# Semaphore counting in the expert (MoE) pair loop: three semaphores start from one, and their waits are renumbered to match

A Trainium2 kernel in raw Bass, reviewed for correctness before it was run.

## The reference

~~~python
import jax, jax.numpy as jnp
from jax import lax
import numpy as np
D_MODEL = 1024
BATCH = 1
SEQ = 256
DEPTH = 1
DEC_BATCH = 8
DEC_SEQ = 1
PAST_LEN = 2048
PAGE_SIZE = 128
N_MEM = 256
SB_HEADS = 8
SB_HEAD_DIM = 64
SB_WIDTH = SB_HEADS * SB_HEAD_DIM
SB_BLOCK = 128
SB_SCALE = SB_HEAD_DIM ** -0.5
SB_BIAS_INIT = -6.0
MEM_HEADS = 4
MEM_HEAD_DIM = 128
MEM_WIDTH = MEM_HEADS * MEM_HEAD_DIM
MEM_SCALE = MEM_HEAD_DIM ** -0.5
RW_HEADS = 8
RW_HEAD_DIM = 64
RW_WIDTH = RW_HEADS * RW_HEAD_DIM
DECAY_LORA = 64
AAA_LORA = 64
GATE_LORA = 128
RW_SPLITS = (RW_WIDTH, RW_WIDTH, RW_WIDTH, DECAY_LORA, AAA_LORA, GATE_LORA)
RW_SHIFT_WIDTH = sum(RW_SPLITS)
RW_GN_EPS = 64e-5
N_EXPERTS = 32
TOP_K = 4
D_FF = D_MODEL
SWIGLU_ALPHA = 1.702
SWIGLU_LIMIT = 7.0
MOE_BLOCK = 128
DN_ALPHA = (2 * DEPTH) ** 0.25
DN_BETA = (8 * DEPTH) ** -0.25
LN_EPS = 1e-5
IN_SPLITS = (SB_WIDTH, SB_WIDTH, SB_WIDTH, MEM_WIDTH, RW_SHIFT_WIDTH, D_MODEL, D_MODEL, D_MODEL)
IN_WIDTH = sum(IN_SPLITS)
kernel_name = 'stickbreak_rwkv7_memxattn_moe_deepnorm_step'
def _split(x, sizes):
    return jnp.split(x, np.cumsum(sizes)[:-1].tolist(), axis=-1)
def _layer_norm(x, g, b):
    xf = x.astype(jnp.float32)
    mu = xf.mean(-1, keepdims=True)
    var = jnp.square(xf - mu).mean(-1, keepdims=True)
    return ((xf - mu) * lax.rsqrt(var + LN_EPS) * g + b).astype(x.dtype)
def _sb_logits(q, k, bias):
    z = jnp.einsum('bqhd,bkhd->bhqk', q, k, preferred_element_type=jnp.float32) * SB_SCALE
    return z + bias.astype(jnp.float32)[None, :, None, None]
def _sb_weights(z, causal):
    log_keep = jnp.where(causal, jax.nn.log_sigmoid(-z), 0.0)
    log_survive = lax.cumsum(log_keep, axis=z.ndim - 1, reverse=True) - log_keep
    return jnp.where(causal, jnp.exp(jax.nn.log_sigmoid(z) + log_survive), 0.0)
def _sb_prompt(q, k, v, bias):
    b, s = q.shape[:2]
    n_blk = s // SB_BLOCK
    q_blocks = jnp.moveaxis(q.reshape(b, n_blk, SB_BLOCK, SB_HEADS, SB_HEAD_DIM), 1, 0)
    k_pos = jnp.arange(s)
    def one_block(args):
        q_blk, blk = args
        q_pos = blk * SB_BLOCK + jnp.arange(SB_BLOCK)
        w = _sb_weights(_sb_logits(q_blk, k, bias), k_pos[None, :] < q_pos[:, None])
        return jnp.einsum('bhqk,bkhd->bqhd', w.astype(v.dtype), v)
    o = lax.map(one_block, (q_blocks, jnp.arange(n_blk)))
    return jnp.moveaxis(o, 0, 1).reshape(b, s, SB_WIDTH)
def _sb_sample(q, k_new, v_new, bias, k_pool, v_pool, layer, page_table):
    b, s = q.shape[:2]
    past = page_table.shape[1] * PAGE_SIZE
    k_past = k_pool[layer][page_table].reshape(b, past, SB_HEADS, SB_HEAD_DIM)
    v_past = v_pool[layer][page_table].reshape(b, past, SB_HEADS, SB_HEAD_DIM)
    z = jnp.concatenate([_sb_logits(q, k_past, bias), _sb_logits(q, k_new, bias)], axis=-1)
    q_pos = past + jnp.arange(s)
    k_pos = jnp.arange(past + s)
    w = _sb_weights(z, k_pos[None, :] < q_pos[:, None])
    o = (jnp.einsum('bhqk,bkhd->bqhd', w[..., :past].astype(v_past.dtype), v_past)
         + jnp.einsum('bhqk,bkhd->bqhd', w[..., past:].astype(v_new.dtype), v_new))
    return o.reshape(b, s, SB_WIDTH).astype(q.dtype)
def _mem_attend(q, mem_k, mem_v):
    s = jnp.einsum('bshd,bmhd->bhsm', q, mem_k, preferred_element_type=jnp.float32) * MEM_SCALE
    p = jax.nn.softmax(s, axis=-1)
    return jnp.einsum('bhsm,bmhd->bshd', p.astype(mem_v.dtype), mem_v)
def _rwkv7(p_rw, shift0, wkv0, mu_rw, w_decay0, w_decay2, w_aaa0, w_aaa2, w_gate2,
           rw_k_k, rw_k_a, rw_r_k, rw_gn_g, rw_gn_b):
    f32 = jnp.float32
    b, s, _ = p_rw.shape
    prev = jnp.concatenate([shift0[:, None, :].astype(p_rw.dtype), p_rw[:, :-1]], axis=1)
    xs = p_rw + mu_rw * (prev - p_rw)
    r, k, v, w_lo, a_lo, g_lo = _split(xs, RW_SPLITS)
    w_raw = (w_decay0 + jnp.tanh(w_lo) @ w_decay2).astype(f32)
    decay = jnp.exp(-jnp.exp(-jax.nn.softplus(-w_raw) - 0.5))
    a = jax.nn.sigmoid((w_aaa0 + a_lo @ w_aaa2).astype(f32))
    g = jax.nn.sigmoid(g_lo) @ w_gate2
    heads = lambda t: t.reshape(b, s, RW_HEADS, RW_HEAD_DIM)
    kk = heads(k.astype(f32) * rw_k_k)
    kk = kk / jnp.maximum(jnp.sqrt(jnp.sum(kk * kk, axis=-1, keepdims=True)), 1e-12)
    k_mod = k.astype(f32) * (1.0 + (a - 1.0) * rw_k_a)
    rh, kh, vh, ah, dh = heads(r.astype(f32)), heads(k_mod), heads(v.astype(f32)), heads(a), heads(decay)
    def step(state, inp):
        r_t, d_t, k_t, v_t, kk_t, a_t = inp
        s_a = jnp.einsum('bhvk,bhk->bhv', state, -kk_t)
        state = (state * d_t[:, :, None, :] + s_a[..., None] * (kk_t * a_t)[:, :, None, :]
                 + v_t[..., None] * k_t[:, :, None, :])
        return state, jnp.einsum('bhvk,bhk->bhv', state, r_t)
    seq_first = lambda t: jnp.moveaxis(t, 1, 0)
    wkv, y = lax.scan(step, wkv0.astype(f32), (seq_first(rh), seq_first(dh), seq_first(kh),
                                               seq_first(vh), seq_first(kk), seq_first(ah)))
    y = jnp.moveaxis(y, 0, 1)
    mu = y.mean(-1, keepdims=True)
    var = jnp.square(y - mu).mean(-1, keepdims=True)
    y = ((y - mu) * lax.rsqrt(var + RW_GN_EPS)).reshape(b, s, RW_WIDTH) * rw_gn_g + rw_gn_b
    bonus = jnp.sum(rh * kh * rw_r_k, axis=-1, keepdims=True) * vh
    y = (y + bonus.reshape(b, s, RW_WIDTH)) * g
    return y.astype(p_rw.dtype), p_rw[:, -1], wkv
def _moe(x, w_router, b_router, w_gate_up, b_gate_up, w_down, b_down):
    lead = x.shape[:-1]
    xf = x.reshape(-1, D_MODEL)
    t = xf.shape[0]
    logits = jnp.dot(xf, w_router, preferred_element_type=jnp.float32) + b_router
    top_logit, top_e = lax.top_k(logits, TOP_K)
    top_p = jax.nn.softmax(top_logit, axis=-1)
    n_pairs = t * TOP_K
    n_blocks = -(-n_pairs // MOE_BLOCK) + N_EXPERTS
    pair_e = top_e.reshape(-1)
    order = jnp.argsort(pair_e)
    sorted_e = pair_e[order]
    sorted_tok = order // TOP_K
    counts = jnp.bincount(pair_e, length=N_EXPERTS)
    padded = (counts + MOE_BLOCK - 1) // MOE_BLOCK * MOE_BLOCK
    pad_end = jnp.cumsum(padded)
    rank = jnp.arange(n_pairs) - (jnp.cumsum(counts) - counts)[sorted_e]
    dest = (pad_end - padded)[sorted_e] + rank
    row_tok = jnp.zeros((n_blocks * MOE_BLOCK,), jnp.int32).at[dest].set(sorted_tok)
    row_w = jnp.zeros((n_blocks * MOE_BLOCK,), jnp.float32).at[dest].set(top_p.reshape(-1)[order])
    block_e = jnp.minimum(jnp.searchsorted(pad_end, jnp.arange(n_blocks) * MOE_BLOCK, side='right'),
                          N_EXPERTS - 1)
    xb = xf[row_tok].reshape(n_blocks, MOE_BLOCK, D_MODEL)
    def expert_block(args):
        xe, e = args
        gu = xe @ w_gate_up[e] + b_gate_up[e]
        glu = jnp.minimum(gu[:, ::2], SWIGLU_LIMIT)
        lin = jnp.clip(gu[:, 1::2], -SWIGLU_LIMIT, SWIGLU_LIMIT)
        h = glu * jax.nn.sigmoid(SWIGLU_ALPHA * glu) * (lin + 1.0)
        return h @ w_down[e] + b_down[e]
    yb = lax.map(expert_block, (xb, block_e)).reshape(-1, D_MODEL)
    y = jnp.zeros((t, D_MODEL), jnp.float32).at[row_tok].add(yb.astype(jnp.float32) * row_w[:, None])
    return y.astype(x.dtype).reshape(*lead, D_MODEL)
def _layer(x, sb_mix, mem_k, mem_v, shift0, wkv0, w_in, sb_bias, mu_rw, w_decay0, w_decay2, w_aaa0,
           w_aaa2, w_gate2, rw_k_k, rw_k_a, rw_r_k, rw_gn_g, rw_gn_b, w_sb_o, w_mem_o, w_rw_o, w_out,
           ln1_g, ln1_b, w_router, b_router, w_gate_up, b_gate_up, w_down, b_down, ln2_g, ln2_b):
    b, s, _ = x.shape
    q_sb, k_sb, v_sb, q_mem, p_rw, g_sb, g_mem, g_rw = _split(x @ w_in, IN_SPLITS)
    sb_heads = lambda t: t.reshape(b, s, SB_HEADS, SB_HEAD_DIM)
    k_sb, v_sb = sb_heads(k_sb), sb_heads(v_sb)
    o_sb = sb_mix(sb_heads(q_sb), k_sb, v_sb, sb_bias)
    o_mem = _mem_attend(q_mem.reshape(b, s, MEM_HEADS, MEM_HEAD_DIM), mem_k, mem_v).reshape(b, s, MEM_WIDTH)
    o_rw, shift, wkv = _rwkv7(p_rw, shift0, wkv0, mu_rw, w_decay0, w_decay2, w_aaa0, w_aaa2, w_gate2,
                              rw_k_k, rw_k_a, rw_r_k, rw_gn_g, rw_gn_b)
    merged = (jax.nn.sigmoid(g_sb) * (o_sb @ w_sb_o) + jax.nn.sigmoid(g_mem) * (o_mem @ w_mem_o)
              + jax.nn.sigmoid(g_rw) * (o_rw @ w_rw_o))
    h = _layer_norm(DN_ALPHA * x + merged @ w_out, ln1_g, ln1_b)
    y = _layer_norm(DN_ALPHA * h + _moe(h, w_router, b_router, w_gate_up, b_gate_up, w_down, b_down),
                    ln2_g, ln2_b)
    return y, k_sb, v_sb, shift, wkv
def setup_inputs(seed: int = 0) -> dict:
    key = jax.random.key(seed)
    keys = iter(jax.random.split(key, 48))
    def nrm(shape, scale):
        return scale * jax.random.normal(next(keys), shape, jnp.float32)
    n_pages = PAST_LEN // PAGE_SIZE
    n_used = DEC_BATCH * n_pages
    n_pool = n_used + max(n_used // 4, 1)
    page_table = jax.random.permutation(next(keys), n_pool)[:n_used].reshape(DEC_BATCH, n_pages).astype(jnp.int32)
    L = DEPTH
    decay_base = jnp.linspace(-6.0, -1.0, RW_WIDTH, dtype=jnp.float32)
    return {
        'x_prompt': nrm((BATCH, SEQ, D_MODEL), 1.0),
        'x_sample': nrm((DEC_BATCH, DEC_SEQ, D_MODEL), 1.0),
        'cache_sb_k': nrm((L, n_pool, PAGE_SIZE, SB_HEADS, SB_HEAD_DIM), 1.0),
        'cache_sb_v': nrm((L, n_pool, PAGE_SIZE, SB_HEADS, SB_HEAD_DIM), 1.0),
        'cache_mem_k': nrm((L, DEC_BATCH, N_MEM, MEM_HEADS, MEM_HEAD_DIM), 1.0),
        'cache_mem_v': nrm((L, DEC_BATCH, N_MEM, MEM_HEADS, MEM_HEAD_DIM), 1.0),
        'state_rw_shift': nrm((L, DEC_BATCH, RW_SHIFT_WIDTH), 1.0),
        'state_rw_wkv': nrm((L, DEC_BATCH, RW_HEADS, RW_HEAD_DIM, RW_HEAD_DIM), 1.0),
        'page_table': page_table,
        'mem_prompt': nrm((BATCH, N_MEM, D_MODEL), 1.0),
        'w_in': nrm((L, D_MODEL, IN_WIDTH), D_MODEL ** -0.5),
        'sb_bias': SB_BIAS_INIT + nrm((L, SB_HEADS), 0.1),
        'mu_rw': jax.random.uniform(next(keys), (L, RW_SHIFT_WIDTH), jnp.float32),
        'w_decay0': decay_base + nrm((L, RW_WIDTH), 0.1),
        'w_decay2': nrm((L, DECAY_LORA, RW_WIDTH), 0.1 * DECAY_LORA ** -0.5),
        'w_aaa0': nrm((L, RW_WIDTH), 0.5),
        'w_aaa2': nrm((L, AAA_LORA, RW_WIDTH), AAA_LORA ** -0.5),
        'w_gate2': nrm((L, GATE_LORA, RW_WIDTH), GATE_LORA ** -0.5),
        'rw_k_k': 0.85 + nrm((L, RW_WIDTH), 0.05),
        'rw_k_a': 1.0 + nrm((L, RW_WIDTH), 0.05),
        'rw_r_k': nrm((L, RW_HEADS, RW_HEAD_DIM), 0.1),
        'rw_gn_g': 1.0 + nrm((L, RW_WIDTH), 0.02),
        'rw_gn_b': nrm((L, RW_WIDTH), 0.02),
        'w_mem_kv': nrm((L, D_MODEL, 2 * MEM_WIDTH), D_MODEL ** -0.5),
        'w_sb_o': nrm((L, SB_WIDTH, D_MODEL), SB_WIDTH ** -0.5),
        'w_mem_o': nrm((L, MEM_WIDTH, D_MODEL), MEM_WIDTH ** -0.5),
        'w_rw_o': nrm((L, RW_WIDTH, D_MODEL), RW_WIDTH ** -0.5),
        'w_out': nrm((L, D_MODEL, D_MODEL), DN_BETA * D_MODEL ** -0.5),
        'ln1_g': 1.0 + nrm((L, D_MODEL), 0.02),
        'ln1_b': nrm((L, D_MODEL), 0.02),
        'w_router': nrm((L, D_MODEL, N_EXPERTS), D_MODEL ** -0.5),
        'b_router': nrm((L, N_EXPERTS), 0.01),
        'w_gate_up': nrm((L, N_EXPERTS, D_MODEL, 2 * D_FF), D_MODEL ** -0.5),
        'b_gate_up': nrm((L, N_EXPERTS, 2 * D_FF), 0.02),
        'w_down': nrm((L, N_EXPERTS, D_FF, D_MODEL), DN_BETA * D_FF ** -0.5),
        'b_down': nrm((L, N_EXPERTS, D_MODEL), 0.02),
        'ln2_g': 1.0 + nrm((L, D_MODEL), 0.02),
        'ln2_b': nrm((L, D_MODEL), 0.02),
    }
def reference(x_prompt, x_sample, cache_sb_k, cache_sb_v, cache_mem_k, cache_mem_v, state_rw_shift,
              state_rw_wkv, page_table, mem_prompt, w_in, sb_bias, mu_rw, w_decay0, w_decay2, w_aaa0,
              w_aaa2, w_gate2, rw_k_k, rw_k_a, rw_r_k, rw_gn_g, rw_gn_b, w_mem_kv, w_sb_o, w_mem_o,
              w_rw_o, w_out, ln1_g, ln1_b, w_router, b_router, w_gate_up, b_gate_up, w_down, b_down,
              ln2_g, ln2_b):
    layer_weights = (w_in, sb_bias, mu_rw, w_decay0, w_decay2, w_aaa0, w_aaa2, w_gate2, rw_k_k, rw_k_a,
                     rw_r_k, rw_gn_g, rw_gn_b, w_sb_o, w_mem_o, w_rw_o, w_out, ln1_g, ln1_b, w_router,
                     b_router, w_gate_up, b_gate_up, w_down, b_down, ln2_g, ln2_b)
    bp = x_prompt.shape[0]
    xp, xs = x_prompt, x_sample
    kp, vp, mkp, mvp, shp, wkp, ks, vs, shs, wks = ([] for _ in range(10))
    for l in range(DEPTH):
        lw = [p[l] for p in layer_weights]
        mem_k, mem_v = _split(mem_prompt @ w_mem_kv[l], (MEM_WIDTH, MEM_WIDTH))
        mem_k = mem_k.reshape(bp, N_MEM, MEM_HEADS, MEM_HEAD_DIM)
        mem_v = mem_v.reshape(bp, N_MEM, MEM_HEADS, MEM_HEAD_DIM)
        xp, k_p, v_p, sh_p, wkv_p = _layer(
            xp, _sb_prompt, mem_k, mem_v, jnp.zeros((bp, RW_SHIFT_WIDTH), xp.dtype),
            jnp.zeros((bp, RW_HEADS, RW_HEAD_DIM, RW_HEAD_DIM), jnp.float32), *lw)
        sb_past = lambda q, k, v, bias, l=l: _sb_sample(q, k, v, bias, cache_sb_k, cache_sb_v, l, page_table)
        xs, k_s, v_s, sh_s, wkv_s = _layer(
            xs, sb_past, cache_mem_k[l], cache_mem_v[l], state_rw_shift[l], state_rw_wkv[l], *lw)
        kp.append(k_p); vp.append(v_p); mkp.append(mem_k); mvp.append(mem_v)
        shp.append(sh_p); wkp.append(wkv_p)
        ks.append(k_s); vs.append(v_s); shs.append(sh_s); wks.append(wkv_s)
    y_prompt, y_sample = xp, xs
    sb_k_prompt, sb_v_prompt = jnp.stack(kp), jnp.stack(vp)
    mem_k_prompt, mem_v_prompt = jnp.stack(mkp), jnp.stack(mvp)
    rw_shift_prompt, rw_wkv_prompt = jnp.stack(shp), jnp.stack(wkp)
    sb_k_sample, sb_v_sample = jnp.stack(ks), jnp.stack(vs)
    rw_shift_sample, rw_wkv_sample = jnp.stack(shs), jnp.stack(wks)
    return (y_prompt, y_sample, sb_k_prompt, sb_v_prompt, mem_k_prompt, mem_v_prompt,
            rw_shift_prompt, rw_wkv_prompt, sb_k_sample, sb_v_sample, rw_shift_sample, rw_wkv_sample)
_drawn_inputs = setup_inputs
def setup_inputs(seed=0):
    import zlib
    import numpy as np
    out = dict(_drawn_inputs(seed))
    spreads = {}
    factors = {'sb_bias': 8.0,
     'w_decay2': 5.724,
     'rw_gn_g': 5.437,
     'rw_gn_b': 5.273,
     'b_router': 3.728,
     'b_gate_up': 8.0,
     'b_down': 6.497,
     'ln2_g': 7.174,
     'ln2_b': 7.285,
     'cache_mem_k': 2.942}
    for name, (base, spread) in spreads.items():
        noise = np.random.default_rng([zlib.crc32(name.encode()), seed]).standard_normal(out[name].shape)
        drawn = base * np.exp(spread * noise) if base else spread * noise
        out[name] = __import__('jax').numpy.asarray(drawn.astype(out[name].dtype))
    for name, factor in factors.items():
        out[name] = (out[name] * factor).astype(out[name].dtype)
    return out
~~~

## The kernel before

This version passed the check below.

Parts that the change does not touch are left out, as marked.

~~~python
from contextlib import ExitStack
import numpy as np
import concourse.bass as bass
from concourse import mybir
F32 = mybir.dt.float32
I32 = mybir.dt.int32
ALU = mybir.AluOpType
ACT = mybir.ActivationFunctionType
AX = mybir.AxisListType
P = 128
D = 1024
KT = D // P
NP_TOK = 256
NB = 8
T = NP_TOK + NB
TOK = [(0, 128), (128, 128), (256, NB)]
PAGE = 128
PAGES = 16
N_PAGES = 160
SBH, SBD = 8, 64
MH, MD = 4, 128
W5 = 512
RWT = 14
FT = 30
IN_W = 6912
GATE0 = 3840
NE = 32
CAP = 64
ROUNDS = -(-T // CAP) - 1
SLOT = 4096
RING = 4
C = 64
ALPHA = 2.0 ** 0.25
SB_SCALE = 0.125
MEM_SCALE = 128.0 ** -0.5
GN_EPS = 64e-5
LN_EPS = 1e-5
DECAY = -float(np.exp(-0.5))
LIMIT = 7.0
SWA = 1.702
# ... lines 41 to 182 left out
def build(nc, A, O):
# ... lines 184 to 186 left out
    G = Groups(psum_plan())
    ctx = ExitStack()
    with ctx:
        def sb(name, shape, dt=F32):
            return ctx.enter_context(nc.sbuf_tensor(name, shape, dt))
        sems = {}
        def sem(name):
            if name not in sems:
                sems[name] = ctx.enter_context(nc.semaphore(name))
            return sems[name]
        bank = [ctx.enter_context(nc.psum_tensor(f"bank{i}", [P, 512], F32)) for i in range(8)]
# ... lines 198 to 230 left out
        YB = 13070
# ... lines 232 to 256 left out
        SN = ar(R0, NB, 4, P)
# ... lines 258 to 349 left out
        def _(sp):
# ... lines 351 to 423 left out
            with sp.If(over > CAP):
                with sp.Fori(0, ROUNDS) as r:
                    with sp.Fori(0, NE // 2) as p:
                        pair_loads(p, (r + 1) * (NE // 2) + p)
        @block.gpsimd
        def _(g):
# ... lines 430 to 437 left out
            link(g.affine_select(out=ident[:], in_=ident[:], compare_op=ALU.not_equal, fill=1.0, base=0,
                                 pattern=[[-1, P]], channel_multiplier=1))
            g.sem_inc(sem("ident_ready"), 1)
            g.dma_start(memr[:, :, :], A["mem_prompt"][0].rearrange("(t p) d -> p t d", p=P)).then_inc(sem("mem_in"), 16)
            vec = lambda n, k: A[n].rearrange("l (t p) -> (l t) p", p=P)
# ... lines 443 to 460 left out
            sel(tri_lt[:], ones[:], ALU.is_gt, 0, [[1, P]], -1)
            g.sem_inc(sem("tri_ready"), 1)
            for i in range(1, 7):
                m = 1 << i
# ... lines 465 to 480 left out
            link(g.memset(eps[:, 1:2], LN_EPS))
            g.sem_inc(sem("masks"), 1)
            def out(dst, src):
                g.dma_start(dst, src).then_inc(sem("out_done"), 16)
# ... lines 485 to 501 left out
            g.wait_ge(sem("out_done"), 16 * n_out)
            g.sem_inc(sem("arena_clear"), 1)
            g.wait_ge(sem("rw_clear"), 1)
            for b in range(NB):
# ... lines 506 to 513 left out
            g.wait_ge(sem("out_done"), 16 * n_out)
            g.sem_inc(sem("arena_clear"), 1)
            for it in range(4):
                n = (it // 2, it % 2)
# ... lines 518 to 544 left out
        def _(pe):
# ... lines 546 to 916 left out
                for tt, (t0, rows) in enumerate(TOK):
                    for half in range(2):
                        nm = ("res", tt, half)
                        if half2 == 0:
                            bs[nm] = start(nm)
                        for k in range(4):
                            last = mm(bs[nm][0:rows, :], mergedT[:, 4 * half2 + k, t0:t0 + rows],
                                      w[:, k, 512 * half:512 * half + 512], half2 == 0 and k == 0, half2 == 1 and k == 3)
                        if half2 == 1:
                            done(nm, last)
            for tt, (t0, rows) in enumerate(TOK):
                pe.wait_ge(sem("h1"), tt + 1)
                for j in range(2):
                    b = start(("h1T", tt, j))
                    for k in range(4):
                        kk = 4 * j + k
                        last = tr(b[:, P * k:P * k + rows], h1[0:rows, tt, kk * P:kk * P + P], rows)
                    done(("h1T", tt, j), last)
            pe.wait_ge(sem("ln_in"), 144)
            for tt, (t0, rows) in enumerate(TOK):
                for j in range(2):
                    gone(pe, ("h1T", tt, j))
                b = start(("logit", tt))
                for k in range(KT):
                    last = mm(b[0:rows, 0:NE], h1T[:, k, t0:t0 + rows], wr[:, k, :], k == 0, k == KT - 1)
                done(("logit", tt), last)
            pe.wait_ge(sem("sel_ready"), 1)
            b = start("rank")
            for tt, (t0, rows) in enumerate(TOK):
                o = b[0:rows, NE * tt:NE * tt + NE]
                for t2 in range(tt):
                    mm(o, ones[:, 0:rows], sel[:, t2, 0:NE], t2 == 0, False)
                mm(o, tri_lt[0:rows, 0:rows], sel[0:rows, tt, 0:NE], tt == 0, True)
            for tt, (t0, rows) in enumerate(TOK):
                last = mm(b[:, 96:96 + NE], ones[0:rows, :], sel[0:rows, tt, 0:NE], tt == 0, tt == 2)
            done("rank", last)
            b = start(("bT", 0))
            for tt, (t0, rows) in enumerate(TOK):
                last = tr(b[0:NE, t0:t0 + rows], wt[0:rows, tt, 0:NE], rows)
            done(("bT", 0), last)
            gone(pe, ("bT", 0))
            for tt, (t0, rows) in enumerate(TOK):
                for half in range(2):
                    b = start(("bd", tt, half))
                    done(("bd", tt, half), mm(b[0:rows, :], wTt[0:NE, t0:t0 + rows], bdrow[0:NE, 512 * half:512 * half + 512], True, True))
            for b in range(8):
                if opened[b]:
                    pe.wait_ge(free[b], opened[b])
            def gather(n_before):
                pe.wait_ge(sem("oneh_ready"), n_before + 1)
                for k in range(KT):
                    for tt, (t0, rows) in enumerate(TOK):
                        last = mm(bank[k // 4][:, (k % 4) * P:(k % 4) * P + P], h1[0:rows, tt, k * P:k * P + P],
                                  oneh[0:rows, tt].rearrange("p a b -> p (a b)"), tt == 0, tt == 2)
                last.then_inc(sem("gathered"), 1)
            def pair(it, gathers):
                pe.wait_ge(sem("xg_ready"), gathers * 2)
                for c in range(12):
                    s = (n_stream + c) % RING
                    ei, j = c // 6, c % 6
                    pe.wait_ge(sem(f"expert{s}_landed"), it * 48 + 16 * (c // RING + 1))
                    if j < 4:
                        w = ring[:, s, :].rearrange("p (k n) -> p k n", k=KT)
                        u = 4 * ei + j
                        if u:
                            pe.wait_ge(sem("up_free"), it * 8 + (u - 1))
                        b = bank[2 + j % 2]
                        for i in range(4):
                            kind, t = i // 2, i % 2
                            for k in range(KT):
                                last = mm(b[:, CAP * i:CAP * i + CAP], w[:, k, 256 * t + kind:256 * t + kind + 255:2],
                                          xg[:, k, CAP * ei:CAP * ei + CAP], k == 0, k == KT - 1)
                        last.then_inc(sem("up_full"), 1)
                    else:
                        w = ring[:, s, :].rearrange("p (k n) -> p k n", k=4)
                        for k in range(4):
                            kf = 4 * (j - 4) + k
                            if kf % 2 == 0:
                                pe.wait_ge(sem("h_ready"), it * 8 + (4 * ei + kf // 2 + 1))
                            for half in range(2):
                                last = mm(bank[4 + half][CAP * ei:CAP * ei + CAP, :], hT[ei][:, kf, :],
                                          w[:, k, 512 * half:512 * half + 512], kf == 0, kf == KT - 1)
                        last.then_inc(sem("down_full"), 1)
                gather(gathers)
                pe.wait_ge(sem("onew_ready"), it + 1)
                pe.wait_ge(sem("up_free"), it * 8 + 7)
                for tt, (t0, rows) in enumerate(TOK):
                    last = tr(bank[2][:, t0:t0 + rows], onew[0:rows, tt].rearrange("p a b -> p (a b)"), rows)
                last.then_inc(sem("onewT_full"), 1)
                pe.wait_ge(sem("onewT_ready"), it + 1)
                pe.wait_ge(sem("y_moved"), it + 1)
                for i in range(6):
                    tt, half = i // 2, i % 2
                    t0, rows = TOK[tt]
                    pe.wait_ge(sem("scatter_added"), it * 6 + max(i - 1, 0))
                    mm(bank[6 + i % 2][0:rows, :], onewT[:, t0:t0 + rows], ysb[:, 512 * half:512 * half + 512],
                       True, True).then_inc(sem("scatter_full"), 1)
            gather(0)
            with pe.Fori(0, NE // 2) as p:
                pair(p, p + 1)
            pe.wait_ge(sem("flag_ready"), 1)
            over = pe.value_load(flag[0:1, 0:1], min_val=0, max_val=T)
            with pe.If(over > CAP):
                with pe.Fori(0, ROUNDS) as r:
                    gather((r + 1) * (NE // 2 + 1))
                    with pe.Fori(0, NE // 2) as p:
                        pair((r + 1) * (NE // 2) + p, (r + 1) * (NE // 2 + 1) + p + 1)
        @block.scalar
        def _(act):
            link = Chain(act, sem("act_chain"))
            def move(name, dst, src_of, func=ACT.Copy, **k):
                b = take(act, name)
                act.activation(dst, src_of(b), func, **k).then_inc(freed_by(name), 1)
            for k in range(0, KT, 2):
                move(("xT", k), xT[:, k, :], lambda b: b[:, 0:T])
            for k in range(0, KT, 2):
                move(("memT", k), memT[:, k, 0:NP_TOK], lambda b: b[:, 0:NP_TOK])
            move("bias_up", bgu[:].rearrange("p a b -> p (a b)"), lambda b: b[:, :])
            for ft in range(FT):
                move(("p", ft), pT[:, ft, :], lambda b: b[:, 0:T])
            gone(act, "params")
            for h in range(MH):
                move(("mk", h), mkT[:, h, :], lambda b: b[:, 0:NP_TOK])
            for tt in range(2):
                move(("mv", tt), mvtok[:, tt, :], lambda b: b[:, :])
            for tt, (t0, rows) in enumerate(TOK):
                move(("kt", tt), ktok[0:rows, tt, :], lambda b: b[0:rows, :])
                move(("vt", tt), vtok[0:rows, tt, :], lambda b: b[0:rows, :])
            for tt in range(2):
                move(("mkt", tt), mktok[:, tt, :], lambda b: b[:, :])
            for j in range(4):
                w = min(512, RWT * P - 512 * j)
                move(("shift_out", j), shout[0:9, 512 * j:512 * j + w], lambda b: b[0:9, 0:w])
            act.wait_ge(sem("negabs_s"), 1)
            link(act.activation(sa_, sa_, ACT.Exp))
            act.activation(sa_, sa_, ACT.Ln, bias=1.0).then_inc(sem("ln_s"), 1)
            act.wait_ge(sem("arg_s"), 2)
            zsf = zs[:].rearrange("p b n h -> p (b n h)")
            act.activation(zsf, sa_, ACT.Exp).then_inc(sem("w_s"), 1)
            for g4 in range(4):
                for hp in range(2):
                    h = 2 * g4 + hp
                    move(("z", g4, hp), zp[:, hp, :], lambda b: b[:, 0:384], ACT.Identity, scale=SB_SCALE, bias=sb_bias[:, h:h + 1])
                act.wait_ge(sem("negabs_p"), g4 + 1)
                link(act.activation(np_, np_, ACT.Exp))
                act.activation(np_, np_, ACT.Ln, bias=1.0).then_inc(sem("ln_p"), 1)
                act.wait_ge(sem("arg_p"), g4 + 1)
                act.activation(wp_, zp, ACT.Exp).then_inc(sem("exp_p"), 1)
                move(("so", g4), pT[:, Q0 + g4, 0:256], lambda b: b[:, 0:256])
            for h in range(MH):
                act.wait_ge(sem("mem_max"), h + 1)
                b = take(act, ("mz", h))
                for qt in range(2):
                    ins = act.activation(mp[:, qt, :], b[:, 256 * qt:256 * qt + 256], ACT.Exp, scale=MEM_SCALE,
                                         bias=mst[:, 2 + qt:3 + qt], accum_out=mst[:, 4 + qt:5 + qt])
                ins.then_inc(freed_by(("mz", h)), 1)
                move(("mpT", h), mpT.rearrange("p a b -> p (a b)"), lambda b: b[:, :])
                move(("mo", h), pT[:, MQ0 + h, 0:256], lambda b: b[:, 0:256])
            b = take(act, "so_s")
            for hp in range(2):
                rows = slice(64 * hp, 64 * hp + 64)
                ins = act.activation(pT[rows, Q0:Q0 + 4, NP_TOK:T],
                                     b[rows, 0:64].rearrange("p (b t two) -> p t b two", t=4, two=2)[:, :, :, hp], ACT.Copy)
# ... lines 1080 to 1102 left out
            act.wait_ge(sem("act_chain"), link.at)
            act.activation(T1[:, :, 0:256], T1[:, :, 0:256], ACT.Exp, scale=-1.0).then_inc(sem("decays"), 1)
            for t in range(4):
                move(("st", t), St[:, t].rearrange("p b v -> p (b v)"), lambda b: b[:, :])
            act.wait_ge(sem("hats"), 1)
            for hp in range(2):
                rows = slice(64 * hp, 64 * hp + 64)
                move(("ys", hp), T1[rows, :, 256:T], lambda b: b[rows, 0:32].rearrange("p (t b) -> p t b", t=4))
            for j in range(8):
                move(("so_out", j), SN[0:64, 4 * (j % 2):4 * (j % 2) + 4, j // 2, :],
                     lambda b: b[0:64, :].rearrange("p (i n) -> p i n", i=4))
            act.wait_ge(sem("arena_clear"), 2)
            for it in range(4):
                tt, hh = it // 2, it % 2
                n = (tt, hh)
                move(("tab",) + n, tokAB.rearrange("p a b -> p (a b)"), lambda b: b[:, :])
                move(("tkv",) + n, tokKV.rearrange("p a b -> p (a b)"), lambda b: b[:, :])
                for lv in range(5):
                    move(("X", lv) + n, Xm.rearrange("p a b -> p (a b)"), lambda b: b[:, :])
                move(("MV",) + n, MVs.rearrange("p a b -> p (a b)"), lambda b: b[:, 0:256])
                move(("Z",) + n, Zs.rearrange("p a b -> p (a b)"), lambda b: b[:, 0:256])
                move(("WT",) + n, WTs.rearrange("p a b -> p (a b)"), lambda b: b[:, 0:256])
                move(("Y",) + n, T1[:, 2 * hh:2 * hh + 2, tt * P:tt * P + P], lambda b: b[:, 0:256].rearrange("p (a b) -> p a b", a=2))
            move("wkv_out", Nm[0].rearrange("p a b -> p (a b)"), lambda b: b[:, :])
            for t in range(4):
                move(("gv", t), T2[:, t, :], lambda b: b[:, 0:T], ACT.Sqrt, bias=eps[:, 0:1])
            act.wait_ge(sem("rw_done"), 1)
            for br in range(3):
                for dt in range(KT):
                    if (br, dt) >= (0, 2):
                        gone(act, ("o", (br * KT + dt - 2) // KT, (dt - 2) % KT))
                    move(("gate", br, dt), sig[:, dt % 2, :], lambda b: b[:, 0:T], ACT.Sigmoid)
            def norm_moments(i):
                act.wait_ge(sem("centred"), i + 1)
                tt = i % 3
                rows = TOK[tt][1]
                src = (h1 if i < 3 else yacc)
                link(act.activation(sq[0:rows, :], src[0:rows, tt, :], ACT.Square, accum_out=st_[0:rows, 8 * tt + 1:8 * tt + 2]))
                act.activation(st_[0:rows, 8 * tt + 2:8 * tt + 3], st_[0:rows, 8 * tt + 1:8 * tt + 2], ACT.Sqrt,
                               scale=1.0 / D, bias=eps[0:rows, 1:2]).then_inc(sem("deviation"), 1)
            for i in range(3):
                norm_moments(i)
            for tt, (t0, rows) in enumerate(TOK):
                for j in range(2):
                    move(("h1T", tt, j), h1T[:, 4 * j:4 * j + 4, t0:t0 + rows],
                         lambda b: b[:, :].rearrange("p (k n) -> p k n", k=4)[:, :, 0:rows])
            for tt, (t0, rows) in enumerate(TOK):
                act.wait_ge(sem("logits"), tt + 1)
                act.activation(tmpE[0:rows, tt, 0:NE], lg[0:rows, tt, 0:NE], ACT.Exp, bias=st_[0:rows, 8 * tt:8 * tt + 1]
                               ).then_inc(sem("exp_logits"), 1)
            move(("bT", 0), wTt[0:NE, :], lambda b: b[0:NE, 0:T])
            def gathered_rows(n_before):
                act.wait_ge(sem("gathered"), n_before + 1)
                for i in range(2):
                    act.activation(xg[:, 4 * i:4 * i + 4, :], bank[i][:, :].rearrange("p (k n) -> p k n", k=4),
                                   ACT.Copy).then_inc(sem("xg_ready"), 1)
            def pair(it, gathers):
                for u in range(8):
                    act.wait_ge(sem("g_ready"), it * 8 + (u + 1))
                    act.activation(sg[u % 2], gb[u % 2], ACT.Sigmoid, scale=SWA).then_inc(sem("sg_ready"), 1)
                act.wait_ge(sem("down_full"), it * 4 + 4)
                for half in range(2):
                    ins = act.activation(ysb[:, 512 * half:512 * half + 512], bank[4 + half][:, :], ACT.Copy)
                ins.then_inc(sem("y_moved"), 1)
                gathered_rows(gathers)
                act.wait_ge(sem("onewT_full"), it + 1)
                act.activation(onewT, bank[2][:, 0:T], ACT.Copy).then_inc(sem("onewT_ready"), 1)
            gathered_rows(0)
            with act.Fori(0, NE // 2) as p:
                pair(p, p + 1)
            act.wait_ge(sem("flag_ready"), 1)
            over = act.value_load(flag[0:1, 0:1], min_val=0, max_val=T)
            with act.If(over > CAP):
                with act.Fori(0, ROUNDS) as r:
                    gathered_rows((r + 1) * (NE // 2 + 1))
                    with act.Fori(0, NE // 2) as p:
                        pair((r + 1) * (NE // 2) + p, (r + 1) * (NE // 2 + 1) + p + 1)
            for i in range(3, 6):
                norm_moments(i)
        @block.vector
        def _(v):
            link = Chain(v, sem("dve_chain"))
            tt_, ts, stt = v.tensor_tensor, v.tensor_scalar, v.scalar_tensor_tensor
            def move(name, dst, src_of):
                b = take(v, name)
                v.tensor_copy(dst, src_of(b)).then_inc(freed_by(name), 1)
            for k in range(1, KT, 2):
                move(("xT", k), xT[:, k, :], lambda b: b[:, 0:T])
            for k in range(1, KT, 2):
                move(("memT", k), memT[:, k, 0:NP_TOK], lambda b: b[:, 0:NP_TOK])
            move("params", pcol[:], lambda b: b[:, 0:42])
            move("shift_in", shT[:].rearrange("p t b -> p (t b)"), lambda b: b[:, 0:RWT * NB])
            for b_ in range(NB):
                q = take(v, ("qb", b_))
                for half in range(2):
                    name = ("K", 2 * b_ + half)
                    arrived(v, name)
                    k = slot(name).rearrange("p (n f) -> p n f", n=8)
                    prod_ = tt_(k, k, q[:, :].unsqueeze(1).to_broadcast([P, 8, W5]), ALU.mult)
                    if half:
                        prod_.then_inc(freed_by(("qb", b_)), 1)
                        gone(v, ("qb", b_))
                    else:
                        link(prod_)
                    v.tensor_reduce(zs[:, b_, 8 * half:8 * half + 8, :], slot(name).rearrange("p (n h d) -> p n h d", n=8, h=SBH),
                                    AX.X, ALU.add).then_inc(sem("k_used"), 1)
            for ft in range(RW0, FT):
                gone(v, ("p", ft))
            v.tensor_copy(psh[:], pT[:, RW0:FT, 255:T]).then_inc(sem("shift_cut"), 1)
            v.wait_ge(sem("k_used"), 2 * NB)
            v.wait_ge(sem("bias_in"), 16)
            z2 = zs[:].rearrange("p b n h -> p (b n) h")
            link(stt(z2, z2, SB_SCALE, sb_bias[:].unsqueeze(1).to_broadcast([P, NB * PAGES, SBH]), ALU.mult, ALU.add))
            zsf = zs[:].rearrange("p b n h -> p (b n h)")
            stt(sa_, zsf, -1.0, zsf, ALU.mult, ALU.min).then_inc(sem("negabs_s"), 1)
            v.wait_ge(sem("ln_s"), 1)
            link(stt(sb_, zsf, 0.0, sa_, ALU.max, ALU.add))
            link(v.memset(spx[:, :, PAGES - 1, :], 0.0))
            spv = sb_.rearrange("p (b n h) -> p b n h", b=NB, n=PAGES)
            for n in range(PAGES - 2, -1, -1):
                ins = tt_(spx[:, :, n, :], spx[:, :, n + 1, :], spv[:, :, n + 1, :], ALU.add)
                if n:
                    link(ins)
                else:
                    ins.then_inc(sem("sp_s"), 1)
            for i in range(2):
                b = take(v, ("cs_s", i))
                c = slice(512 * i, 512 * i + 512)
                ins = tt_(sa_[:, c], zsf[:, c], b[:, :], ALU.subtract)
                ins.then_inc(freed_by(("cs_s", i)), 1)
            for i in range(2):
                gone(v, ("cs_s", i))
            v.sem_inc(sem("arg_s"), 2)
            v.wait_ge(sem("tri_ready"), 1)
            tri2 = tri_lt[:].unsqueeze(1).to_broadcast([P, 2, P])
# ... lines 1238 to 1240 left out
            for g4 in range(4):
# ... lines 1242 to 1244 left out
                v.wait_ge(sem("ln_p"), g4 + 1)
                link(stt(sp_, zp, 0.0, np_, ALU.max, ALU.add))
                causal(sp_).then_inc(sem("sp_p"), 1)
                for hp in range(2):
# ... lines 1249 to 1276 left out
            v.wait_ge(sem("mk_used"), 2)
            v.sem_inc(sem("zm"), 1)
            b = take(v, "mzT")
            link(v.reduce_max(mst[0:32, 10:11], b[0:32, 0:256], AX.X))
# ... lines 1281 to 1285 left out
            v.wait_ge(sem("arena_clear"), 1)
            v.sem_inc(sem("rw_clear"), 1)
            for g0 in range(0, RWT, 4):
                n = min(4, RWT - g0)
# ... lines 1290 to 1296 left out
                link(ins)
            v.sem_inc(sem("mixed"), 1)
            R, Kx, Vx = pT[:, RW0:RW0 + 4, :], pT[:, 20:24, :], pT[:, 24:28, :]
            def per_tile(dst, src, c0, op=ALU.mult, op1=None, s2=None):
# ... lines 1301 to 1308 left out
            for t in range(4):
                gone(v, ("kn", t))
            link(ts(T2, T2, 1e-12, None, ALU.max))
            link(v.reciprocal(T2, T2))
            link(tt_(KK, KK, T2, ALU.mult))
# ... lines 1314 to 1426 left out
            link(tt_(R, T1, GG, ALU.mult))
            v.sem_inc(sem("rw_done"), 3)
            for br in range(3):
                for dt in range(KT):
# ... lines 1431 to 1435 left out
                    else:
                        tt_(prod, b[:, 0:T], sig[:, dt % 2, :], ALU.mult).then_inc(freed_by(("o", br, dt)), 1)
                        gone(v, ("o", br, dt))
                        link(tt_(mergedT[:, dt, :], mergedT[:, dt, :], prod, ALU.add))
            v.sem_inc(sem("merged"), 1)
            def normalise(x, tt, i, g_, b_, ready):
                rows = TOK[tt][1]
                xr_ = x[0:rows, tt, :]
                s = lambda j: st_[0:rows, 8 * tt + j:8 * tt + j + 1]
                link(v.reduce_sum(s(0), xr_, AX.X))
                link(ts(s(3), s(0), 1.0 / D, None, ALU.mult))
                ts(xr_, xr_, s(3), None, ALU.subtract).then_inc(sem("centred"), 1)
                v.wait_ge(sem("deviation"), i + 1)
                link(v.reciprocal(s(4), s(2)))
                link(stt(xr_, xr_, s(4), g_[0:rows, :], ALU.mult, ALU.mult))
                tt_(xr_, xr_, b_[0:rows, :], ALU.add).then_inc(sem(ready), 1)
            v.wait_ge(sem("ln_in"), 144)
            for tt, (t0, rows) in enumerate(TOK):
                for half in range(2):
                    b = take(v, ("res", tt, half))
                    c = slice(512 * half, 512 * half + 512)
                    stt(h1[0:rows, tt, c], xres[0:rows, tt, c], ALPHA, b[0:rows, :], ALU.mult, ALU.add
                        ).then_inc(freed_by(("res", tt, half)), 1)
                for half in range(2):
                    gone(v, ("res", tt, half))
                normalise(h1, tt, tt, lng, lnb, "h1")
            v.memset(pos, -1.0)
            link(v.memset(wt, 0.0))
            for tt, (t0, rows) in enumerate(TOK):
                s = lambda j, n=1: st_[0:rows, 8 * tt + j:8 * tt + j + n]
                L, E, S_, W_ = (a[0:rows, tt, 0:NE] for a in (lg, tmpE, sel, wt))
                b = take(v, ("logit", tt))
                tt_(L, b[0:rows, 0:NE], brt[0:rows, :], ALU.add).then_inc(freed_by(("logit", tt)), 1)
                gone(v, ("logit", tt))
                link(v.max(mx8[0:rows, 8 * tt:8 * tt + 8], L))
                m = lambda j: mx8[0:rows, 8 * tt + j:8 * tt + j + 1]
                ts(s(0), m(0), -1.0, None, ALU.mult).then_inc(sem("logits"), 1)
                link(ts(S_, L, m(3), None, ALU.is_gt))
                link(ts(W_, L, m(3), None, ALU.is_equal))
                link(v.reduce_sum(s(1), S_, AX.X))
                link(ts(s(2), s(1), -1.0, 4.0, ALU.mult, ALU.add))
                link(v.tensor_tensor_scan(pos[0:rows, tt, 0:NE], ones[0:rows, 0:NE], W_, 0.0, ALU.mult, ALU.add))
                link(stt(W_, pos[0:rows, tt, 0:NE], s(2), W_, ALU.is_le, ALU.mult))
                link(tt_(S_, S_, W_, ALU.add))
                v.wait_ge(sem("exp_logits"), tt + 1)
                link(tt_(E, E, S_, ALU.mult))
                link(v.reduce_sum(s(3), E, AX.X))
                link(v.reciprocal(s(4), s(3)))
                link(ts(W_, E, s(4), None, ALU.mult))
            v.sem_inc(sem("sel_ready"), 1)
            b = take(v, "rank")
            for tt, (t0, rows) in enumerate(TOK):
                link(stt(pos[0:rows, tt, 0:NE], b[0:rows, NE * tt:NE * tt + NE], 1.0, sel[0:rows, tt, 0:NE], ALU.add, ALU.mult))
                link(ts(pos[0:rows, tt, 0:NE], pos[0:rows, tt, 0:NE], -1.0, None, ALU.add))
            v.reduce_max(st_[:, 5:6], b[:, 96:96 + NE], AX.X).then_inc(freed_by("rank"), 1)
            gone(v, "rank")
            v.tensor_copy(flag[:], st_[:, 5:6]).then_inc(sem("flag_ready"), 1)
            for tt, (t0, rows) in enumerate(TOK):
                for half in range(2):
                    b = take(v, ("bd", tt, half))
                    v.tensor_copy(yacc[0:rows, tt, 512 * half:512 * half + 512], b[0:rows, :]).then_inc(freed_by(("bd", tt, half)), 1)
            for tt in range(3):
                for half in range(2):
                    gone(v, ("bd", tt, half))
            def one_hot(p, n_before, first=False):
                if not first:
                    v.wait_ge(sem("gathered"), n_before)
                tt_(oneh, iota[:].unsqueeze(1).unsqueeze(1).to_broadcast([P, 3, 2, CAP]),
                    pos[:, :, bass.ds(2 * p, 2)].unsqueeze(3).to_broadcast([P, 3, 2, CAP]), ALU.is_equal
                    ).then_inc(sem("oneh_ready"), 1)
            def pair(p, it, gathers):
                v.wait_ge(sem("onewT_full"), it)
                v.wait_ge(sem("oneh_ready"), gathers)
                tt_(onew, oneh, wt[:, :, bass.ds(2 * p, 2)].unsqueeze(3).to_broadcast([P, 3, 2, CAP]), ALU.mult
                    ).then_inc(sem("onew_ready"), 1)
                v.wait_ge(sem("onew_ready"), it + 1)
                one_hot(p + 1, gathers)
                for u in range(8):
                    ei, j = u // 4, u % 4
                    z, g_, s_ = zu[u % 2], gb[u % 2], sg[u % 2]
                    v.wait_ge(sem("up_full"), it * 8 + (u + 1))
                    tt_(z, bank[2 + j % 2][:, 0:4 * CAP].rearrange("p (a b) -> p a b", a=4),
                        bgu[:, 4 * j:4 * j + 4, bass.ds(2 * p + ei, 1)].to_broadcast([P, 4, CAP]), ALU.add
                        ).then_inc(sem("up_free"), 1)
                    v.wait_ge(sem("up_free"), it * 8 + (u + 1))
                    ts(g_, z[:, 0:2], LIMIT, None, ALU.min).then_inc(sem("g_ready"), 1)
                    ts(z[:, 2:4], z[:, 2:4], LIMIT, -LIMIT, ALU.min, ALU.max).then_inc(sem("swiglu_step"), 1)
                    v.wait_ge(sem("swiglu_step"), it * 16 + (2 * u + 1))
                    v.wait_ge(sem("g_ready"), it * 8 + (u + 1))
                    stt(z[:, 0:2], z[:, 2:4], 1.0, g_, ALU.add, ALU.mult).then_inc(sem("swiglu_step"), 1)
                    v.wait_ge(sem("swiglu_step"), it * 16 + (2 * u + 2))
                    v.wait_ge(sem("sg_ready"), it * 8 + (u + 1))
                    tt_(hT[ei][:, 2 * j:2 * j + 2, :], z[:, 0:2], s_, ALU.mult).then_inc(sem("h_ready"), 1)
                for i in range(6):
                    tt, half = i // 2, i % 2
                    rows = TOK[tt][1]
                    c = slice(512 * half, 512 * half + 512)
                    v.wait_ge(sem("scatter_full"), it * 6 + (i + 1))
                    v.wait_ge(sem("scatter_added"), it * 6 + i)
                    tt_(yacc[0:rows, tt, c], yacc[0:rows, tt, c], bank[6 + i % 2][0:rows, :], ALU.add
                        ).then_inc(sem("scatter_added"), 1)
            one_hot(0, 0, True)
            with v.Fori(0, NE // 2) as p:
                pair(p, p, p + 1)
            v.wait_ge(sem("flag_ready"), 1)
            over = v.value_load(flag[0:1, 0:1], min_val=0, max_val=T)
            with v.If(over > CAP):
                with v.Fori(0, ROUNDS) as r:
                    ts(pos, pos, float(-CAP), None, ALU.add).then_inc(sem("pos_moved"), 1)
                    v.wait_ge(sem("pos_moved"), r + 1)
                    one_hot(0, (r + 1) * (NE // 2 + 1))
                    with v.Fori(0, NE // 2) as p:
                        pair(p, (r + 1) * (NE // 2) + p, (r + 1) * (NE // 2 + 1) + p + 1)
                v.wait_ge(sem("scatter_added"), 6 * (ROUNDS + 1) * (NE // 2))
            v.wait_ge(sem("scatter_added"), 6 * (NE // 2))
            for tt, (t0, rows) in enumerate(TOK):
                link(stt(yacc[0:rows, tt, :], h1[0:rows, tt, :], ALPHA, yacc[0:rows, tt, :], ALU.mult, ALU.add))
                normalise(yacc, tt, 3 + tt, ln2g, ln2b, "y_ready")
_INS = ["x_prompt", "x_sample", "cache_sb_k", "cache_sb_v", "cache_mem_k", "cache_mem_v", "state_rw_shift",
        "state_rw_wkv", "page_table", "mem_prompt", "w_in", "sb_bias", "mu_rw", "w_decay0", "w_decay2", "w_aaa0",
        "w_aaa2", "w_gate2", "rw_k_k", "rw_k_a", "rw_r_k", "rw_gn_g", "rw_gn_b", "w_mem_kv", "w_sb_o", "w_mem_o",
        "w_rw_o", "w_out", "ln1_g", "ln1_b", "w_router", "b_router", "w_gate_up", "b_gate_up", "w_down", "b_down",
        "ln2_g", "ln2_b"]
_OUTS = {"y_prompt": (1, 256, 1024), "y_sample": (8, 1, 1024), "sb_k_prompt": (1, 1, 256, 8, 64),
         "sb_v_prompt": (1, 1, 256, 8, 64), "mem_k": (1, 1, 256, 4, 128), "mem_v": (1, 1, 256, 4, 128),
         "shift_prompt": (1, 1, 1792), "wkv_prompt": (1, 1, 8, 64, 64), "sb_k_sample": (1, 8, 1, 8, 64),
         "sb_v_sample": (1, 8, 1, 8, 64), "shift_sample": (1, 8, 1792), "wkv_sample": (1, 8, 8, 64, 64)}
def kernel(**inputs):
    import concourse.bacc as bacc
    from concourse.bass_utils import run_bass_kernel_spmd
    nc = bacc.Bacc("TRN2", target_bir_lowering=False, num_devices=1)
    arrays, ins = {}, {}
    for name in _INS:
        a = np.ascontiguousarray(inputs[name])
        arrays[f"in_{name}"] = a
        ins[name] = nc.dram_tensor(f"in_{name}", a.shape, mybir.dt.from_np(a.dtype), kind="ExternalInput").ap()
    outs = {n: nc.dram_tensor(f"out_{n}", s, F32, kind="ExternalOutput").ap() for n, s in _OUTS.items()}
    build(nc, ins, outs)
    r = run_bass_kernel_spmd(nc, [arrays], core_ids=[0])
    return tuple(r.results[0][f"out_{n}"] for n in _OUTS)
~~~

## The change

The expert loop hands PSUM banks and one-hot tiles between PE, Vector and Scalar with running counts, and on the first trip some of those waits asked for a count of zero. This version gives `up_free`, `onewT_full` and `scatter_added` one opening increment each, from the engine that already produces them. Every wait on the three is raised by one, so each wait in the loop asks for a positive count while the order of work stays as it was.

~~~diff
--- before.py
+++ after.py
@@ -978,9 +978,9 @@
                     if j < 4:
                         w = ring[:, s, :].rearrange("p (k n) -> p k n", k=KT)
                         u = 4 * ei + j
                         if u:
-                            pe.wait_ge(sem("up_free"), it * 8 + (u - 1))
+                            pe.wait_ge(sem("up_free"), it * 8 + u)
                         b = bank[2 + j % 2]
                         for i in range(4):
                             kind, t = i // 2, i % 2
                             for k in range(KT):
@@ -998,20 +998,21 @@
                                           w[:, k, 512 * half:512 * half + 512], kf == 0, kf == KT - 1)
                         last.then_inc(sem("down_full"), 1)
                 gather(gathers)
                 pe.wait_ge(sem("onew_ready"), it + 1)
-                pe.wait_ge(sem("up_free"), it * 8 + 7)
+                pe.wait_ge(sem("up_free"), it * 8 + 8)
                 for tt, (t0, rows) in enumerate(TOK):
                     last = tr(bank[2][:, t0:t0 + rows], onew[0:rows, tt].rearrange("p a b -> p (a b)"), rows)
                 last.then_inc(sem("onewT_full"), 1)
                 pe.wait_ge(sem("onewT_ready"), it + 1)
                 pe.wait_ge(sem("y_moved"), it + 1)
                 for i in range(6):
                     tt, half = i // 2, i % 2
                     t0, rows = TOK[tt]
-                    pe.wait_ge(sem("scatter_added"), it * 6 + max(i - 1, 0))
+                    pe.wait_ge(sem("scatter_added"), it * 6 + (max(i - 1, 0) + 1))
                     mm(bank[6 + i % 2][0:rows, :], onewT[:, t0:t0 + rows], ysb[:, 512 * half:512 * half + 512],
                        True, True).then_inc(sem("scatter_full"), 1)
+            pe.sem_inc(sem("onewT_full"), 1)
             gather(0)
             with pe.Fori(0, NE // 2) as p:
                 pair(p, p + 1)
             pe.wait_ge(sem("flag_ready"), 1)
@@ -1164,9 +1165,9 @@
                 for half in range(2):
                     ins = act.activation(ysb[:, 512 * half:512 * half + 512], bank[4 + half][:, :], ACT.Copy)
                 ins.then_inc(sem("y_moved"), 1)
                 gathered_rows(gathers)
-                act.wait_ge(sem("onewT_full"), it + 1)
+                act.wait_ge(sem("onewT_full"), it + 2)
                 act.activation(onewT, bank[2][:, 0:T], ACT.Copy).then_inc(sem("onewT_ready"), 1)
             gathered_rows(0)
             with act.Fori(0, NE // 2) as p:
                 pair(p, p + 1)
@@ -1503,9 +1504,9 @@
                 tt_(oneh, iota[:].unsqueeze(1).unsqueeze(1).to_broadcast([P, 3, 2, CAP]),
                     pos[:, :, bass.ds(2 * p, 2)].unsqueeze(3).to_broadcast([P, 3, 2, CAP]), ALU.is_equal
                     ).then_inc(sem("oneh_ready"), 1)
             def pair(p, it, gathers):
-                v.wait_ge(sem("onewT_full"), it)
+                v.wait_ge(sem("onewT_full"), it + 1)
                 v.wait_ge(sem("oneh_ready"), gathers)
                 tt_(onew, oneh, wt[:, :, bass.ds(2 * p, 2)].unsqueeze(3).to_broadcast([P, 3, 2, CAP]), ALU.mult
                     ).then_inc(sem("onew_ready"), 1)
                 v.wait_ge(sem("onew_ready"), it + 1)
@@ -1516,9 +1517,9 @@
                     v.wait_ge(sem("up_full"), it * 8 + (u + 1))
                     tt_(z, bank[2 + j % 2][:, 0:4 * CAP].rearrange("p (a b) -> p a b", a=4),
                         bgu[:, 4 * j:4 * j + 4, bass.ds(2 * p + ei, 1)].to_broadcast([P, 4, CAP]), ALU.add
                         ).then_inc(sem("up_free"), 1)
-                    v.wait_ge(sem("up_free"), it * 8 + (u + 1))
+                    v.wait_ge(sem("up_free"), it * 8 + (u + 2))
                     ts(g_, z[:, 0:2], LIMIT, None, ALU.min).then_inc(sem("g_ready"), 1)
                     ts(z[:, 2:4], z[:, 2:4], LIMIT, -LIMIT, ALU.min, ALU.max).then_inc(sem("swiglu_step"), 1)
                     v.wait_ge(sem("swiglu_step"), it * 16 + (2 * u + 1))
                     v.wait_ge(sem("g_ready"), it * 8 + (u + 1))
@@ -1530,11 +1531,13 @@
                     tt, half = i // 2, i % 2
                     rows = TOK[tt][1]
                     c = slice(512 * half, 512 * half + 512)
                     v.wait_ge(sem("scatter_full"), it * 6 + (i + 1))
-                    v.wait_ge(sem("scatter_added"), it * 6 + i)
+                    v.wait_ge(sem("scatter_added"), it * 6 + (i + 1))
                     tt_(yacc[0:rows, tt, c], yacc[0:rows, tt, c], bank[6 + i % 2][0:rows, :], ALU.add
                         ).then_inc(sem("scatter_added"), 1)
+            v.sem_inc(sem("up_free"), 1)
+            v.sem_inc(sem("scatter_added"), 1)
             one_hot(0, 0, True)
             with v.Fori(0, NE // 2) as p:
                 pair(p, p, p + 1)
             v.wait_ge(sem("flag_ready"), 1)
@@ -1545,10 +1548,10 @@
                     v.wait_ge(sem("pos_moved"), r + 1)
                     one_hot(0, (r + 1) * (NE // 2 + 1))
                     with v.Fori(0, NE // 2) as p:
                         pair(p, (r + 1) * (NE // 2) + p, (r + 1) * (NE // 2 + 1) + p + 1)
-                v.wait_ge(sem("scatter_added"), 6 * (ROUNDS + 1) * (NE // 2))
-            v.wait_ge(sem("scatter_added"), 6 * (NE // 2))
+                v.wait_ge(sem("scatter_added"), 6 * (ROUNDS + 1) * (NE // 2) + 1)
+            v.wait_ge(sem("scatter_added"), 6 * (NE // 2) + 1)
             for tt, (t0, rows) in enumerate(TOK):
                 link(stt(yacc[0:rows, tt, :], h1[0:rows, tt, :], ALPHA, yacc[0:rows, tt, :], ALU.mult, ALU.add))
                 normalise(yacc, tt, 3 + tt, ln2g, ln2b, "y_ready")
 _INS = ["x_prompt", "x_sample", "cache_sb_k", "cache_sb_v", "cache_mem_k", "cache_mem_v", "state_rw_shift",
~~~

## The check

The check is the build for the chip, then a run in the instruction-level simulator with its race detector on. The run must end, and the outputs must be finite and agree with the reference within bounds. The ways it can end:

A. it passes
B. a data race: two accesses to the same memory (SBUF, PSUM or DRAM) that nothing orders, a PSUM bank conflict among them
C. a semaphore race: a wait that different increments can meet, or an increment or clear that is not ordered with a wait and can change what the wait sees
D. deadlock or hang: instructions wait on each other for ever, whether the build finds the cycle, the simulator stops, or the run times out
E. NaN or inf turns up in an output or on the way
F. wrong values: finite, but they differ from the reference by more than the check allows
G. a read of memory that was never written or still holds another tile's data, or an access out of bounds
H. the build refuses the kernel: no space, an operand or instruction that the hardware rules do not allow, or a check of the builder such as low-precision accumulation
I. the chip stops the program with an error

## The review, before the run

The change touches only counts, so the test is whether every wait on the three semaphores still names the same event. An unshifted wait would release one event early. A wait shifted too far could hang.

**`up_free`.** Vector adds 1 before the loop and 1 per unit `u`, so unit `u` of trip `it` leaves `it*8+u+2`.
- PE writes unit `u` into `bank[2 + j % 2]` and needs unit `u-2` drained, which is count `it*8+u`. The new wait is `it * 8 + u`.
- With `it=0, u=1` the target is 1, met by the opening increment. With `it=1, u=1` it is 9, which means all eight units of trip 0.
- `u=0` still has no wait. Bank 2 was last read by Scalar's `onewT` copy, and PE has waited on `onewT_ready`.
- The transpose into bank 2 needs unit 6 drained, count `it*8+8`. That is the new wait.
- Vector's wait on its own add is `it * 8 + (u + 2)`, exactly the count that add leaves.

**`onewT_full`.** PE adds 1 before `gather(0)` and 1 per pair, so pair `it` leaves `it+2`.
- Scalar's copy waits for `it + 2`, which is this pair's transpose.
- Vector's overwrite of `onew` waits for `it + 1`, which is the previous pair's transpose. On trip 0 it is the opening increment.
- The new dependence of Vector on PE at trip 0 cannot close a cycle. Before `pe.sem_inc`, PE waits only on `free[b]` and earlier handoffs. Vector's share is finished by the `("bd", tt, half)` moves and Scalar's by the `("bT", 0)` move, all ahead of their loops. `one_hot(0, 0, True)` is also issued before Vector's wait.

**`scatter_added`.** Vector adds 1, then 6 per pair, so add `i` leaves `it*6+i+2`.
- PE's wait is `it * 6 + (max(i - 1, 0) + 1)`. For `i=2` that is `it*6+2`, so add 0 has released bank 6. For `i=0` or `i=1` it is `it*6+1`, so the whole previous pair is added.
- Vector's wait `it * 6 + (i + 1)` is its previous add.
- The final waits are 6·16+1 = 97 and, in the overflow branch, 6·5·16+1 = 481. Both equal the true totals.

**Overflow rounds.** They pass `it = (r+1)*16+p` into the same functions, and the opening increments sit outside every loop and `If`. The offset is therefore applied once and stays constant.

**Semaphore races.** Each semaphore still has one producing engine. The Trainium skill's PSUM page warns that a sequencer-only increment does not show that earlier engine work has completed. Here nothing uses the opening increments as completion signals: oneh, xg, the weights and the banks are guarded by `oneh_ready`, `xg_ready`, `expert{s}_landed` and `free[b]`. Each `sem_inc` also precedes every counted instruction in its own stream, so it is always the first count. Waits of 2 and above are still met by the same instruction as before.

**Data order.** Each wait reaches the same or a later event than before, so no ordering edge is lost. The `zu`, `gb`, `sg`, `hT`, `onewT` and `ysb` handoffs keep their other semaphores unchanged.

**Build and numerics.** There is no new semaphore, tile, shape or operand. The method `sem_inc` is already used on Vector and GpSimd. The arithmetic is identical.

**Least trusted place.** The omitted weight-stream code, `pair_loads` on the sync engine, has to know when a ring slot is free. If it counted `up_free`, it would now run one unit early and overwrite `ring`. PE's own `up_full` and `down_full` are the natural signals for slot reuse, since they mark the matmuls that read the slot. Every shown use of the three shifted semaphores was updated.

Chances: A 90%, B 3%, C 2%, D 2%, E 0.5%, F 1%, G 0.5%, H 0.5%, I 0.5%.

Forecast: A

## The result

The version passed the check.

## Which parts matter

Each of these was run through the same check:

- the change without its part at lines 982 to 982 (from `pe.wait_ge(sem("up_free"), it * 8 + (u - 1))`) of the kernel before: failed with a data race ("PsumBankConflict: PSUM bank conflict (core 0): PE WRITE(bank2) and the earlier DVE READ(bank2) both use PSUM bank 2, partitions 0-31, and nothing orders them: the earlier instruction is DVE instruction #499 and engine PE is only synchronized with DVE instructions through #496. Two engines may not access one 2048-byte PSUM bank within the same 32-partition quadrant at the same time, reads included and whether or not their bytes overlap (here partitions 0-127 on DVE and 0-127 on PE): the bank is one single-ported RAM per partition and the hardware does not")
- the change without its part at lines 1011 to 1168 (from `pe.wait_ge(sem("scatter_added"), it * 6 + max(i - 1, 0))`) of the kernel before: deadlocked ("DeadlockException: Deadlock detected! / simulate(): machine quiescent with 41 timeline(s) still parked — deadlock: /   core 0 I-3741: parked on SemWait { wait: SyncWait { sync_type: semaphore, id: 136, ant_name: Some("up_full"), wait_mode: sem_ge_imm, wait_value: Some(3), wait_reg: None }, receive_overhead_ns: 0 }")
- the change without its part at lines 1534 to 1550 (from `v.wait_ge(sem("scatter_added"), it * 6 + i)`) of the kernel before: deadlocked ("DeadlockException: Deadlock detected! / simulate(): machine quiescent with 43 timeline(s) still parked — deadlock: /   core 0 I-10839: parked on DeviceAcquire { device: Engine { engine: DVE, component: WAIT_STAGE }, role: OTHER, parts: DeviceParts { mask: 65535, mode: 0 } }")

## Why

The change opens three running counts at one and raises every wait shown on them by one. It holds because each raised wait still names the same event, or the opening increment where the old wait asked for zero, and because each opening increment is issued before anything that needs it. The left-out runs show both halves are needed.

**`up_free`, PSUM banks 2 and 3.** Vector issues `v.sem_inc(sem("up_free"), 1)` once. The `tt_` that drains unit `u` of trip `it` then leaves `it*8+u+2`. PE writes unit `u` into `bank[2 + j % 2]`, so it needs unit `u-2` drained, which is `it*8+u`; that is the new wait.
- With the old `it * 8 + (u - 1)`, unit 2 of trip 0 asks for 1. The opening increment meets that before unit 0 is read.
- The run without this part failed with a PSUM bank conflict: PE writing bank 2 against a DVE read of bank 2 that nothing orders.
- That run does not tie its DVE instruction to a trip.

**`onewT_full`.** In Vector's `pair`, `v.wait_ge(sem("onewT_full"), it + 1)` precedes all eight `up_free` adds. In PE's `pair`, the transpose that raises `onewT_full` follows all eight units, and unit 2 of trip 0 first waits for `up_free` 2, meaning unit 0 drained.
- Without `pe.sem_inc(sem("onewT_full"), 1)`, Vector on trip 0 waits for PE's transpose while PE waits for Vector's first drain.
- The run without lines 1011 to 1168 removed that increment and deadlocked. A wait for `up_full` 3 was parked, which fits PE stopping after two units.
- The message does not name that waiter's engine. Vector, stopped at the top of `pair`, cannot have reached its own wait for 3, so the waiter probably lies in the code left out.
- The full version does not close this cycle, because the PE increment stands ahead of PE's expert loop.
- Scalar's `it + 2` is this pair's transpose. Left at `it + 1`, it could read bank 2 one transpose early (not run).

**Vector's waits on its own adds.** After unit 0 Vector waits for `it * 8 + (u + 2)`, which is 2 on trip 0. Its own add supplies one and the opening increment the other, and no other shown code raises `up_free`.
- The run without lines 1534 to 1550 drops the opening increments of `up_free` and `scatter_added`. Vector's unit 0 add leaves 1, and Vector then waits for 2 itself.
- That run deadlocked. The message shows an instruction parked for DVE's wait stage, which agrees with Vector being stuck.

**`scatter_added`, banks 6 and 7.** Add `i` leaves `it*6+i+2`. PE's wait at `i=2` is `it*6+2`, so add 0 has released bank 6. The last count is 1 + 6·16 = 97, equal to the final wait. With `ROUNDS` = 4 the overflow total is 1 + 6·5·16 = 481, also equal.

**A wait that is not decisive.** PE's `it * 8 + 8` before the transpose is probably covered already. The second expert's down matmuls wait for `h_ready` at `it*8+8`, and Vector reaches that only after all eight drains. Leaving 7 there would likely do no harm (not run).

**Not settled.** No run isolates the final waits, Scalar's `it + 2` or Vector's `it + 1`. Nothing printed shows whether the `over > CAP` branch ran.

## On a chip

The Trainium skill's PSUM page says colliding accesses to one bank and quadrant end with a hardware error and that a sequencer-only increment is no completion signal; by the code, the three opening increments stand for no earlier work, so nothing printed gives a reason to expect trouble there. Whether the overflow rounds behave on a chip stays open, because nothing shown says that branch was executed.

## The review in hindsight

The review forecast A and was right. What decided it was giving each increment a number, "unit `u` of trip `it` leaves `it*8+u+2`", and comparing every wait with the event it needs. It also checked a new cross-engine dependence, Vector waiting on PE at trip 0, and closed it by the place of the opening increment and of `one_hot(0, 0, True)`.

Its opening rule, that "An unshifted wait would release one event early" and a wait shifted too far could hang, is borne out for the parts that were run. The run with the old PE wait on `up_free` met a bank conflict, and the two runs that lost opening increments deadlocked.

The review did not say which waits are covered by others, which takes nothing from its counts. PE's wait before the transpose is probably covered by `h_ready`, which the matmul code for `j` of 4 and 5 shows. Its doubt about `pair_loads` was fair for code left out, and the pass answers it for the path that ran.

## What to carry to other kernels

When a change shifts a semaphore's starting count, write down the count each increment leaves and match every wait to the event it needs, on every engine and in the final waits. Here one unshifted wait gave a PSUM bank conflict, and raised waits without their opening increment gave deadlocks. Check also that no wait ahead of an opening increment in its own engine's stream depends on work which that increment releases. A sequencer-only increment may open a count, but the Trainium skill's PSUM page says it does not show that earlier engine work is complete.
